# A change to a kernel

A Trainium2 kernel in raw Bass. Each change is traced through the code before it is run; then its result is given, and at the end why.

## The inputs

From the reference program:

~~~python
D_MODEL = 1024
BATCH = 1
SEQ = 512
DEPTH = 2
N_MIXERS = 3
EXPAND = 2
D_INNER = EXPAND * D_MODEL
GLA_HEADS = 4
GLA_DK = D_MODEL // GLA_HEADS
GLA_DV = D_INNER // GLA_HEADS
GLA_RANK = 16
GLA_GATE_NORM = 16.0
GLA_CHUNK = 64
DSA_HEADS = 16
DSA_HEAD_DIM = D_INNER // DSA_HEADS
IDX_HEADS = 8
IDX_DIM = 64
TOPK_MAX = 256
Q_BLOCK = 128
ATTN_SCALE = DSA_HEAD_DIM ** -0.5
INDEX_SCALE = (IDX_HEADS ** -0.5) * (IDX_DIM ** -0.5)
CONV_WIDTH = 31
ROPE_THETA = 500000.0
DSA_ROT_DIM = DSA_HEAD_DIM // 4
IDX_ROT_DIM = IDX_DIM // 4
PLE_DIM = 256
ALPHA = (2 * DEPTH) ** 0.25
BETA = (8 * DEPTH) ** -0.25
NORM_EPS = 1e-5
GLA_IN = 2 * GLA_HEADS * GLA_DK + 2 * D_INNER + GLA_RANK
DSA_IN = 2 * D_INNER + 2 * DSA_HEAD_DIM + IDX_HEADS * IDX_DIM + IDX_DIM + IDX_HEADS
CONV_IN = 3 * D_INNER
DEPTH_2 = 1
N_GROUPS = 5
HEAD_DIM = 64
GROUP_HEADS = 4
GROUP_W = GROUP_HEADS * HEAD_DIM
MIX_W = N_GROUPS * GROUP_W
N_MEM = 256
CHUNK = 128
CONV_K = 4
RWKV_DECAY_RANK = 16
EPS = 1e-6
def setup_inputs(seed=0):
    out = dict(first_inputs(seed))
    for name, value in second_inputs(seed + 1).items():
        if name != "x":
            out[name + "_2"] = value
    return out
def setup_inputs(seed=0):
    import zlib
    import numpy as np
    out = dict(_drawn_inputs(seed))
    spreads = {}
    factors = {'gla_b_a': 5.111,
     'gla_gn_g': 8.0,
     'sgu_norm_g_2': 24.543,
     'sgu_b_2': 11.357,
     'fox_q_g_2': 8.0,
     'fox_k_g_2': 8.0,
     'mlstm_conv_b_2': 24.234,
     'mlstm_i_b_2': 64.0,
     'mlstm_f_b_2': 39.76,
     'rwkv_w2_2': 7.352,
     'rwkv_a0_2': 6.832,
     'rwkv_k_k_2': 200.0,
     'rwkv_k_a_2': 3.127,
     'rwkv_ln_g_2': 9.198,
     'mem_norm_g_2': 8.0,
     'mem_q_g_2': 8.0,
     'mem_k_g_2': 8.0,
     'mlstm_out_g_2': 6.084}
    for name, (base, spread) in spreads.items():
        noise = np.random.default_rng([zlib.crc32(name.encode()), seed]).standard_normal(out[name].shape)
        drawn = base * np.exp(spread * noise) if base else spread * noise
        out[name] = jnp.asarray(drawn.astype(out[name].dtype))
    for name, factor in factors.items():
        out[name] = (out[name] * factor).astype(out[name].dtype)
    return out
~~~

## The kernel

This version passes the check below. Parts that the changes do not touch are left out, as marked.

~~~python
from contextlib import ExitStack
import numpy as np
import concourse.bass as bass
from concourse import mybir
from concourse.alu_op_type import AluOpType as ALU
F32 = mybir.dt.float32
F32R = mybir.dt.float32r
I32 = mybir.dt.int32
U32 = mybir.dt.uint32
ACT = mybir.ActivationFunctionType
AX = mybir.AxisListType.X
P = 128
T = 512
NT = T // P
D = 1024
KD = D // P
DI = 2048
KI = DI // P
COLS = 512
SEMAPHORES = 140
CHUNK = 256
RING = 2
# ... lines 23 to 26 left out
GLA_HEADS, GLA_DK, GLA_DV, GLA_RANK, GLA_CHUNK, GATE_NORM = 4, 256, 512, 16, 64, 16.0
NCH = T // GLA_CHUNK
# ... lines 29 to 32 left out
        self.past = {}
# ... lines 34 to 49 left out
    def add(self, name, n):
        self.count[name] += n
        return n
# ... lines 53 to 59 left out
class Program:
# ... lines 61 to 63 left out
        self.sem = Semaphores(nc, self.ctx)
    def sb(self, stack, name, shape, dtype=F32, side="left"):
        return stack.enter_context(self.nc.sbuf_tensor(name, shape, dtype, side=side))
# ... lines 67 to 70 left out
    def make_ring(self, sb):
        self.ring_at = self.address()
        self.w_high = sb("w_high", [P, RING, KD, CHUNK], F32R)
        self.w_low = sb("w_low", [P, RING, KD, CHUNK], F32R)
        self.w_ring = sb("w_ring", [P, RING, KD, CHUNK], F32)
        self.w_landed = [self.ctx.enter_context(self.nc.semaphore(f"w_landed{i}")) for i in range(RING)]
        self.w_high_made, self.w_low_made = (self.ctx.enter_context(self.nc.semaphore(n)) for n in ("w_high_made", "w_low_made"))
        self.landed_count = [0] * RING
        self.chunks = []
        self.splits = []
        self.chunk_used = []
        self.loaded = self.highs = self.lows = 0
        self.load_limit = 0
    def add_chunk(self, w, ranges, row=0, split=True, most=D):
# ... lines 85 to 98 stand in the diff
            for row in range(0, w.shape[0], most):
                self.add_chunk(w, [(c, min(c + CHUNK, b))], row, split, most)
        return first
    def release(self, name):
        self.chunk_used.append((self.sem[name], self.sem.count[name]))
# ... lines 104 to 110 stand in the diff
                    if split >= self.highs:
                        break
                    sp.wait_ge(self.w_low_made, split + 1)
                else:
                    if n - RING >= len(self.chunk_used):
# ... lines 116 to 123 stand in the diff
            i, n = self.highs, self.splits[self.highs]
            _, k, cols, _, landed = self.chunks[n]
            act.wait_ge(self.w_landed[n % RING], landed)
# ... lines 127 to 149 stand in the diff
        (lhs_high, lhs_low), (rhs_high, rhs_low) = lhs, rhs
        self.product(out, lhs_high, rhs_high, first, False)
        self.product(out, lhs_high, rhs_low, False, False)
        return self.product(out, lhs_low, rhs_high, False, last)
def to_feature_major_pe(g, pe, before, src, nk, nt, banks):
    nc, turned = g.nc, "turned"
    sem, past, add = g.sem, g.sem.past, g.sem.add
    done = ["turned_by_act", "turned_by_dve"]
# ... lines 158 to 166 left out
    sem, past, add = g.sem, g.sem.past, g.sem.add
# ... lines 168 to 172 left out
    sem, past, add = g.sem, g.sem.past, g.sem.add
    for k in range(1, nk, 2):
        dve.wait_ge(sem["turned"], past["turned"] + seen + k + 1)
        src = g.ps[:, banks[k % len(banks)], 0:n]
# ... lines 177 to 181 left out
def columns(parts, k, cols=slice(None)):
    return [part[:, k, cols] for part in parts]
def split_feature_major_pe(g, pe, before, src, nk, nt, banks, ks=None):
    sem, past, add = g.sem, g.sem.past, g.sem.add
# ... lines 186 to 192 left out
def split_feature_major_act(g, act, before, dst, nk, banks, scale=None, ks=None):
    sem, past, add = g.sem, g.sem.past, g.sem.add
# ... lines 195 to 198 left out
def split_feature_major_dve(g, dve, before, dst, nk, banks, scale=None, ks=None):
    sem, past, add = g.sem, g.sem.past, g.sem.add
# ... lines 201 to 206 left out
    nc, t, ps = g.nc, g.t, g.ps
    NFQ = HALF + IDX_HALF
    sem, past, count, add = g.sem, g.sem.past, g.sem.count, g.sem.add
# ... lines 210 to 222 left out
        both = g.sb(stack, "both", [P, 2, NT, NFQ])
# ... lines 224 to 333 left out
def phase_gla(g, mix_a, mix_b, gT, first):
    nc, t = g.nc, g.t
    sem, past, count, add = g.sem, g.sem.past, g.sem.count, g.sem.add
    NF = GLA_HEADS * GLA_DK // P
    DT = GLA_DK // P
    C = GLA_CHUNK
    AHEAD = NT - 1
    with ExitStack() as stack:
# ... lines 342 to 358 left out
        sq = qT[:, 0, :]
# ... lines 360 to 365 left out
        ps = g.ps
        HALVES = COLS // CHUNK
# ... lines 368 to 671 left out
    g.sem.end_phase(barrier=False)
def turn_token_tile_pe(g, pe, seen, src, j, banks):
    sem, past, add = g.sem, g.sem.past, g.sem.add
    for half, bank in enumerate(banks):
# ... lines 676 to 680 left out
    sem, past, add = g.sem, g.sem.past, g.sem.add
    for half, bank in enumerate(banks):
# ... lines 683 to 686 left out
    sem, past, add = g.sem, g.sem.past, g.sem.add
    for half, bank in enumerate(banks):
        dve.wait_ge(sem["turned_high"], past["turned_high"] + seen + half + 1)
        at = slice(half * KD // 2, (half + 1) * KD // 2), slice(j * P, (j + 1) * P)
        g.nc.vector.tensor_tensor(dst[1][:, at[0], at[1]], g.ps[:, bank, :].rearrange("p (k t) -> p k t", t=P), dst[0][:, at[0], at[1]].bitcast(F32),
                                  ALU.subtract).then_inc(sem["turned_low"], add("turned_low", 1))
def phase_post(g, layer, gT, first, then_norm, gT_at):
    nc, t = g.nc, g.t
    sem, past, count, add = g.sem, g.sem.past, g.sem.count, g.sem.add
    NH = D // COLS
    KP = 2
    HALVES = COLS // CHUNK
    LAST = NH * HALVES - 1
    ps = g.ps
# ... lines 701 to 876 left out
                dve.wait_ge(sem["x_back"], past["x_back"] + 16)
# ... lines 878 to 959 left out
                sp.dma_start(x[:], x_from).then_inc(sem["x_back"], add("x_back", 16))
# ... lines 961 to 968 left out
    g.sem.end_phase(barrier=False)
# ... lines 970 to 981 left out
def phase_dsa(g, qT, zT, gT, first):
    nc, t, ps = g.nc, g.t, g.ps
    sem, past, count, add = g.sem, g.sem.past, g.sem.count, g.sem.add
    IT = IDX_HEADS * IDX_DIM // P
    with ExitStack() as stack:
# ... lines 987 to 1017 left out
        if block:
# ... lines 1019 to 1050 left out
                def project(n, ks=range(KD)):
                    if n % PER == 0 and 0 in ks:
                        chunk[0] = g.chunk(pe, c_heads + n // PER)
                    w = chunk[0]
                    if 0 not in ks:
                        pass
                    elif n < 2:
                        pe.wait_ge(sem["kiT_ready" if n == 0 else "wi_copied"], past["kiT_ready" if n == 0 else "wi_copied"] + 1)
                    else:
                        b = n - 2
                        done = "q_copied" if b < DSA_HEADS else "z_gated"
                        pe.wait_ge(sem[done], past[done] + b % DSA_HEADS + 1)
                    for k in ks:
                        ins = g.split_product(ps[:, 6 + n % 2, :], columns(w, k, slice(n % PER * P, (n % PER + 1) * P)), columns(g.xT, k), k == 0, k == KD - 1)
                    if KD - 1 not in ks:
                        return
                    ins.then_inc(sem["head_ready"], add("head_ready", 1))
                    if n % PER == PER - 1:
                        g.release("head_ready")
# ... lines 1070 to 1124 left out
            def _(act):
# ... lines 1126 to 1146 left out
                def project(n):
                    h = n % DSA_HEADS
                    act.wait_ge(sem["head_ready"], past["head_ready"] + n + 1)
                    src = ps[:, 6 + n % 2, :]
                    if n < DSA_HEADS:
                        nc.scalar.activation(qT[:, h, :], src, ACT.Copy).then_inc(sem["q_copied"], add("q_copied", 1))
                    elif h < n_silu:
                        nc.scalar.activation(zT[:, h, :], src, ACT.Silu).then_inc(sem["z_gated"], add("z_gated", 1))
                    else:
                        nc.scalar.activation(zT[:, h, :], src, ACT.Tanh, scale=0.5).then_inc(sem["z_tanh"], add("z_tanh", 1))
                    if n % PER == PER - 1:
                        g.split_high(act, c_heads + n // PER + 1 + RING)
# ... lines 1159 to 1170 left out
                def exps(h):
                    for j in range(NT):
# ... lines 1173 to 1175 left out
                        row = prob[:, h % 2, j, 0:(j + 1) * P]
# ... lines 1177 to 1198 left out
            def _(dve):
# ... lines 1200 to 1227 left out
                def project(n):
                    h = n - DSA_HEADS
                    dve.wait_ge(sem["z_tanh"], past["z_tanh"] + h - n_silu + 1)
                    nc.vector.scalar_tensor_tensor(out=zT[:, h, :], in0=zT[:, h, :], scalar=1.0, in1=ps[:, 6 + n % 2, :],
                                                   op0=ALU.add, op1=ALU.mult).then_inc(sem["z_gated"], add("z_gated", 1))
# ... lines 1233 to 1273 left out
                def normalise(h):
# ... lines 1275 to 1279 left out
                    for j in range(NT):
# ... lines 1281 to 1283 left out
                        row = prob[:, h % 2, j, 0:(j + 1) * P]
# ... lines 1285 to 1311 left out
            def _(pool):
# ... lines 1313 to 1328 left out
                def project(n):
                    if n % PER == PER - 1:
                        g.split_low(pool, c_heads + n // PER + 1 + RING)
# ... lines 1332 to 1350 left out
    g.sem.end_phase(barrier=False)
GH, HD = 4, 64
GW = GH * HD
N_MEM = 256
MT = N_MEM // P
# ... lines 1356 to 1361 left out
D0 = C0 + 5 * GW + 2 * GH
M0 = D0 + 4 * GW + 2 * RANK2
# ... lines 1364 to 1369 stand in the diff
                           (D0 + GW, D0 + GW + RANK2), (D0 + 3 * GW + RANK2, D0 + 3 * GW + 2 * RANK2)],
                 "zA": [(A0 + 2 * GW, B0)], "zB": [(B0 + 3 * GW + GH, C0)],
# ... lines 1372 to 1375 left out
def phase_project(g, s, first):
    nc, t, ps = g.nc, g.t, g.ps
    sem, past, count, add = g.sem, g.sem.past, g.sem.count, g.sem.add
# ... lines 1379 to 1381 left out
    tiles = []
    def tok(c, col, width, engine, what):
        tiles.extend((w2[c], col, width, j, engine, what) for j in range(NT))
    def fm(c, col, n, engine, what, width=P):
# ... lines 1386 to 1408 left out
    with ExitStack() as stack:
        per = D // T
# ... lines 1411 to 1417 left out
        sq = [s.mixT[:, 4 * MT + half, :].rearrange("p (a d) -> p a d", d=GW) for half in range(2)]
        ss = s.head_ss
# ... lines 1420 to 1422 left out
        if block:
# ... lines 1424 to 1458 left out
            def _(act):
# ... lines 1460 to 1486 left out
                last = 0
                for i, (c, col, width, j, engine, what) in enumerate(tiles):
                    if c != last:
                        g.split_high(act, c_in + c + RING)
                        last = c
# ... lines 1492 to 1596 left out
def phase_heads(g, s):
    nc, t, ps = g.nc, g.t, g.ps
    sem, past, count, add = g.sem, g.sem.past, g.sem.count, g.sem.add
    with ExitStack() as stack:
        ksq = s.mixT[:, 0, :].rearrange("p (j d) -> p j d", j=MT)
        ss = g.sb(stack, "mem_ss", [P, MT * GH])
# ... lines 1603 to 1681 left out
    sem, add = g.sem, g.sem.add
# ... lines 1683 to 1687 left out
    sem, past, add = g.sem, g.sem.past, g.sem.add
    for i in range(2):
        dve.wait_ge(sem["y_turned"], past["y_turned"] + i + 1)
        g.nc.vector.tensor_tensor(s.mixT[:, mix_tile + i, :], g.ps[:, banks[i], :], s.zT[:, z_tile + i, :], ALU.mult).then_inc(sem["y_gated"], add("y_gated", 1))
def phase_fox(g, s):
    nc, t, ps = g.nc, g.t, g.ps
    sem, past, count, add = g.sem, g.sem.past, g.sem.count, g.sem.add
# ... lines 1695 to 1808 left out
def phase_mem(g, s):
    nc, t, ps = g.nc, g.t, g.ps
    sem, past, count, add = g.sem, g.sem.past, g.sem.count, g.sem.add
    PAIRS = GH // 2
# ... lines 1813 to 1942 left out
def phase_mlstm(g, s):
    nc, t, ps = g.nc, g.t, g.ps
    sem, past, count, add = g.sem, g.sem.past, g.sem.count, g.sem.add
    PAIRS = GH // 2
    with ExitStack() as stack:
# ... lines 1948 to 1953 left out
        y, sq = (g.room[:, 2, 2 * i:2 * i + 2, :].rearrange("p a (b d) -> p (a b) d", d=GW) for i in range(2))
        ss = g.sb(stack, "mlstm_ss", [P, NT * GH])
# ... lines 1956 to 2022 left out
                act.wait_ge(sem["before"], past["before"] + 1)
# ... lines 2024 to 2081 left out
                    nc.vector.tensor_tensor(s.decay[:], s.log_decay[:], s.decay[:], ALU.subtract).then_inc(sem["before"], add("before", 1))
# ... lines 2083 to 2132 left out
def phase_rwkv(g, s, w_out):
    nc, t, ps = g.nc, g.t, g.ps
    sem, past, count, add = g.sem, g.sem.past, g.sem.count, g.sem.add
    C = 64
    PAIRS = GH // 2
    LEVELS = 6
    with ExitStack() as stack:
        new = lambda name, shape: g.sb(stack, name, shape)
        shifted = s.shifted
        LT = new("LT", [P, NT, GH, P])
        RBT = new("RBT", [P, NT, GH, P])
        ar = new("ar", [P, PAIRS, NT, 2, P])
        bt = new("bt", [P, PAIRS, T])
        kt = new("kt", [P, PAIRS, T])
        end_decay = s.end_decay
        tok = new("rwkv_tok", [P, 4, NT, GW])
        bonus = new("bonus", [P, NT, GH])
        WT = new("WT", [P, PAIRS, T])
        U = new("U", [P, NT, GW])
# ... lines 2152 to 2170 stand in the diff
        with nc.Block("rwkv_prep", no_gpsimd_drain=True) as block:
            @block.vector
            def _(dve):
                tiles = lambda x: x.rearrange("p a (j t) -> p a j t", j=NT)
                for i in range(PAIRS):
                    nc.vector.tensor_tensor(ar[:, i, :, 0, :], tiles(s.kk[:])[:, i], tiles(s.decay[:])[:, i], ALU.mult).then_inc(sem["at"], add("at", 1))
                for i in range(PAIRS):
                    nc.vector.tensor_tensor(ar[:, i, :, 1, :], tiles(r_)[:, i], tiles(s.decay_at[:])[:, i], ALU.mult).then_inc(sem["rt"], add("rt", 1))
                dve.wait_ge(sem["at"], past["at"] + PAIRS)
                nc.vector.tensor_tensor(s.kk[:], s.kk[:], s.a_gate[:], ALU.mult).then_inc(sem["b_made"], add("b_made", 1))
                dve.wait_ge(sem["b_made"], past["b_made"] + 1)
                nc.vector.tensor_tensor(bt[:], s.kk[:], s.grow[:], ALU.mult).then_inc(sem["bt"], add("bt", 1))
                nc.vector.tensor_tensor(kt[:], k_, s.grow[:], ALU.mult).then_inc(sem["kt"], add("kt", 1))
                dve.wait_ge(sem["bt"], past["bt"] + 1)
# ... lines 2185 to 2198 left out
            def _(pe):
# ... lines 2200 to 2203 left out
                for n, which in enumerate(which for which in order for _ in range(NT // 2)):
# ... lines 2205 to 2209 left out
                    elif which == 3:
                        pe.wait_ge(sem["at"], past["at"] + PAIRS)
                    for j in (2 * j2, 2 * j2 + 1):
                        for i in range(PAIRS):
                            src = (hats[0][:, i, j * P:(j + 1) * P], hats[1][:, i, j * P:(j + 1) * P], v_[:, i, j * P:(j + 1) * P], ar[:, i, j, 0, :])[which]
                            at = (j - 2 * j2) * GW + i * P
                            ins = nc.tensor.transpose(ps[:, 4 + n % 4, at:at + P], src, g.ident[:])
                    ins.then_inc(sem["tok_turned"], add("tok_turned", 1))
            @block.sync
# ... lines 2219 to 2226 stand in the diff
            @block.tensor
            def _(pe):
                for j in range(NT):
                    tile = slice(j * P, (j + 1) * P)
                    for a, x in enumerate((bt, kt)):
# ... lines 2232 to 2259 left out
                    ins.then_inc(sem["X_ready"], add("X_ready", 1))
# ... lines 2261 to 2276 left out
                for j in range(NT):
# ... lines 2278 to 2281 left out
                    for h in range(GH):
                        rows = slice((h % 2) * HD, (h % 2 + 1) * HD)
                        at = (h // 2) * T + j * P
# ... lines 2285 to 2288 left out
                    ins.then_inc(sem["Mv_ready"], add("Mv_ready", 1))
                for j in range(NT):
                    pe.wait_ge(sem["Mv_copied"], past["Mv_copied"] + j + 1)
                    for h in range(GH):
                        ins = g.product(ps[:, 4 + j // 2, (j % 2) * GW + h * HD:(j % 2) * GW + (h + 1) * HD], TiT[:, j, h, :], sa[:, j, h * HD:(h + 1) * HD])
# ... lines 2294 to 2312 stand in the diff
                    if c:
                        pe.wait_ge(sem["state_new"], past["state_new"] + PAIRS * c)
                    for h in range(GH):
                        rows = slice((h % 2) * HD, (h % 2 + 1) * HD)
                        ins = g.product(ps[toks, h % 2, (h // 2) * HD:(h // 2 + 1) * HD], WT[rows, h // 2, c * C:(c + 1) * C], state[rows, c, h // 2, :])
                    ins.then_inc(sem["WS_ready"], add("WS_ready", 1))
# ... lines 2319 to 2358 stand in the diff
                        act.wait_ge(sem["X_ready"], past["X_ready"] + n + 1)
                        if m > 1:
                            act.wait_ge(sem["YT_ready"], past["YT_ready"] + n - NT + 1)
                        nc.scalar.activation(X[:, j], ps[:, n % 2, :].rearrange("p (h t) -> p h t", h=GH), ACT.Copy).then_inc(sem["X_copied"], add("X_copied", 1))
                act.wait_ge(sem["WT_ready"], past["WT_ready"] + NT)
                for i in range(PAIRS):
                    nc.scalar.activation(WT[:, i, :], ps[:, i, :], ACT.Copy).then_inc(sem["WT_copied"], add("WT_copied", 1))
                for j in range(NT):
                    act.wait_ge(sem["Mv_ready"], past["Mv_ready"] + j - j % 2 + 2)
                    nc.scalar.activation(sa[:, j, :], ps[:, 2 + j // 2, (j % 2) * GW:(j % 2 + 1) * GW], ACT.Copy).then_inc(sem["Mv_copied"], add("Mv_copied", 1))
# ... lines 2369 to 2391 stand in the diff
                    nc.gpsimd.tensor_tensor(s.mix_parts[1][:, tiles, :], s.mixT[:, tiles, :], s.mix_parts[0][:, tiles, :].bitcast(F32), ALU.subtract).then_inc(sem["mix_low"], add("mix_low", 1))
                pool.wait_ge(sem["U_ready"], past["U_ready"] + NT)
                g.split_low(pool)
            @block.vector
            def _(dve):
                for j in range(NT):
                    for a, dsts in enumerate(((LT, RBT), (MTt, RKT))):
                        for i in range(PAIRS):
# ... lines 2400 to 2402 left out
                            for w, (dst, mask) in enumerate(zip(dsts, (g.after64, g.not_before64))):
                                nc.vector.tensor_tensor(dst[:, j, 2 * i:2 * i + 2, :], both[:, :, w, :],
                                                                              mask[:].unsqueeze(1).to_broadcast([P, 2, P]), ALU.mult).then_inc(sem["pair_masked"], add("pair_masked", 1))
# ... lines 2406 to 2419 left out
                        dve.wait_ge(sem["X_ready"], past["X_ready"] + n - 1)
# ... lines 2421 to 2424 left out
                for n in range(total):
# ... lines 2426 to 2428 left out
                    if m < LEVELS - 1:
# ... lines 2430 to 2434 left out
                        nc.vector.tensor_tensor(Ti[:, j], Ti[:, j], ps[:, 2 + n % 2, :].rearrange("p (h t) -> p h t", h=GH), ALU.subtract).then_inc(sem["Ti_new"], add("Ti_new", 1))
                    dve.wait_ge(sem["YT_ready"], past["YT_ready"] + n + 1)
                    if n >= NT:
                        dve.wait_ge(sem["TiT_new"], past["TiT_new"] + n - NT + 1)
# ... lines 2439 to 2494 stand in the diff
                out_tiles = g.out[0].rearrange("(j p) d -> p j d", p=P)
                for n in range(D // COLS):
                    for j in range(NT):
                        sp.wait_ge(sem["out_added"], past["out_added"] + n * NT + j + 1)
                        sp.dma_start(out_tiles[:, j, n * COLS:(n + 1) * COLS], x_back[:, j, n * COLS:(n + 1) * COLS]).then_inc(sem["out_landed"], add("out_landed", 16))
                sp.wait_ge(sem["out_landed"], past["out_landed"] + 16 * NT * (D // COLS))
        g.sem.end_phase()
def second_block(g, first):
# ... lines 2503 to 2505 left out
    with ExitStack() as kept:
        new = lambda name, shape: g.sb(kept, name, shape)
        mix_at = g.address()
        s.mixT = new("mixT", [P, MIX_TILES, T])
# ... lines 2510 to 2513 left out
        with ExitStack() as raw:
# ... lines 2515 to 2517 left out
            with ExitStack() as mid:
                new = lambda name, shape: g.sb(mid, name, shape)
# ... lines 2520 to 2551 left out
def build(nc, t, out, upto=99, dump=None):
    g = Program(nc, t, out)
    with g.ctx:
# ... lines 2555 to 2559 left out
        g.ident, g.ones, g.not_before, g.after, g.same64, g.not_before64, g.after64 = (sb(name, [P, P]) for name in names)
        g.keep_state = sb("keep_state", [P, T])
        g.cols = sb("cols", [P, P])
# ... lines 2563 to 2570 left out
        g.ps = g.ctx.enter_context(nc.psum_tensor("ps", [P, 8, COLS], F32))
        g.vec_rows, at = [], {}
        row = 0
        def vec(name, view, width=P):
# ... lines 2575 to 2613 left out
        post_first.append(g.add_chunks(t["dsa_w_out"][0], 0, D))
        g.add_chunks(t["ple_gate_w"][1], 0, D)
        second_first = len(g.chunks)
        for name in SECOND_CHUNKS:
# ... lines 2618 to 2624 stand in the diff
        with ExitStack() as stack:
            mix_at = g.address()
            mix_a, mix_b = (g.sb(stack, f"mix_{n}", [P, KI, T]) for n in "ab")
            gT = [g.alias(f"gT_{part}", [P, KI, T], F32R, mix_at + 4 * KI * T * i) for i, part in enumerate(("high", "low"))]
# ... lines 2629 to 2660 left out
~~~

## The check

Each version is built for the chip and then run in the instruction-level simulator with its race detector on. The run must end, and the outputs must be finite and agree with the reference within bounds. A version can fail by a data race, a semaphore race, a deadlock, NaN or inf, wrong values, a read of memory that it has not written, or a refusal by the build. The simulator fills memory that was never written with NaN and refuses most reads of bytes that still belong to an earlier tile.

## Change 1, to the kernel above

~~~diff
--- before.py
+++ after.py
@@ -85,14 +85,26 @@
         rows = min(most, w.shape[0] - row)
         sources, at = [], 0
         for a, b in ranges:
-            sources.append((w[row:row + rows, a:b].rearrange("(k p) n -> p k n", p=P), at, b - a))
+            sources.append((w[row:row + rows, a:b].rearrange("(k p) n -> p k n", p=P), 0, rows // P, at, b - a))
             at += b - a
+        return self.add_sources(sources, rows // P, at, split)
+    def add_sources(self, sources, k, cols, split=True):
         n = len(self.chunks)
         self.landed_count[n % RING] += 16 * len(sources)
-        self.chunks.append((sources, rows // P, at, len(self.splits) if split else None, self.landed_count[n % RING]))
+        self.chunks.append((sources, k, cols, len(self.splits) if split else None, self.landed_count[n % RING]))
         if split:
             self.splits.append(n)
         return n
+    def add_rows(self, w, tiles, a, b):
+        sources, at = [], 0
+        for first, last in tiles:
+            sources.append((w[first * P:last * P, a:b].rearrange("(k p) n -> p k n", p=P), at, at + last - first, 0, b - a))
+            at += last - first
+        return self.add_sources(sources, at, b - a)
+    def slot(self, ring, i, k, cols):
+        if cols <= CHUNK:
+            return ring[:, i, 0:k, 0:cols]
+        return ring[:, i].rearrange("p (a b) n -> p a (b n)", b=cols // CHUNK)[:, 0:k, :]
     def add_chunks(self, w, a, b, split=True, most=D):
         first = len(self.chunks)
         for c in range(a, b, CHUNK):
@@ -104,7 +116,7 @@
     def load_chunks(self, sp, upto=None):
         upto = min(len(self.chunk_used) + 2 * RING, self.load_limit, len(self.chunks) if upto is None else upto)
         for n in range(self.loaded, upto):
-            sources, k, _, _, _ = self.chunks[n]
+            sources, k, width, _, _ = self.chunks[n]
             if n >= RING:
                 split = self.chunks[n - RING][3]
                 if split is not None:
@@ -116,8 +128,8 @@
                         break
                     used, products = self.chunk_used[n - RING]
                     sp.wait_ge(used, products)
-            for src, at, cols in sources:
-                sp.dma_start(self.w_ring[:, n % RING, 0:k, at:at + cols], src).then_inc(self.w_landed[n % RING], 16)
+            for src, k0, k1, at, cols in sources:
+                sp.dma_start(self.slot(self.w_ring, n % RING, k, width)[:, k0:k1, at:at + cols], src).then_inc(self.w_landed[n % RING], 16)
             self.loaded = n + 1
     def split_high(self, act, upto):
         while self.highs < len(self.splits) and self.splits[self.highs] < min(upto, self.load_limit):
@@ -127,23 +139,23 @@
             if i >= RING:
                 used, products = self.chunk_used[self.splits[i - RING]]
                 act.wait_ge(used, products)
-            self.nc.scalar.activation(self.w_high[:, i % RING, 0:k, 0:cols], self.w_ring[:, n % RING, 0:k, 0:cols], ACT.Copy).then_inc(self.w_high_made, 1)
+            self.nc.scalar.activation(self.slot(self.w_high, i % RING, k, cols), self.slot(self.w_ring, n % RING, k, cols), ACT.Copy).then_inc(self.w_high_made, 1)
             self.highs += 1
     def split_low(self, pool, upto=None):
         while self.lows < self.highs and (upto is None or self.splits[self.lows] < upto):
             i, n = self.lows, self.splits[self.lows]
             _, k, cols, _, _ = self.chunks[n]
             pool.wait_ge(self.w_high_made, i + 1)
-            self.nc.gpsimd.tensor_tensor(self.w_low[:, i % RING, 0:k, 0:cols], self.w_ring[:, n % RING, 0:k, 0:cols],
-                                         self.w_high[:, i % RING, 0:k, 0:cols].bitcast(F32), ALU.subtract).then_inc(self.w_low_made, 1)
+            self.nc.gpsimd.tensor_tensor(self.slot(self.w_low, i % RING, k, cols), self.slot(self.w_ring, n % RING, k, cols),
+                                         self.slot(self.w_high, i % RING, k, cols).bitcast(F32), ALU.subtract).then_inc(self.w_low_made, 1)
             self.lows += 1
     def chunk(self, pe, n):
         _, k, cols, split, landed = self.chunks[n]
         if split is None:
             pe.wait_ge(self.w_landed[n % RING], landed)
-            return self.w_ring[:, n % RING, 0:k, 0:cols]
+            return self.slot(self.w_ring, n % RING, k, cols)
         pe.wait_ge(self.w_low_made, split + 1)
-        return [w[:, split % RING, 0:k, 0:cols] for w in (self.w_high, self.w_low)]
+        return [self.slot(w, split % RING, k, cols) for w in (self.w_high, self.w_low)]
     def product(self, out, lhs, rhs, first=True, last=True, check=True):
         return self.nc.tensor.matmul(out, lhs, rhs, start=first, stop=last, skip_group_check=not check)
     def split_product(self, out, lhs, rhs, first, last):
@@ -1364,6 +1376,7 @@
 IN2 = M0 + 2 * GW
 GATES = 3 * GH
 MIX_TILES = 5 * GW // P
+OWN_TILES = (6, 7)
 SECOND_CHUNKS = {"uA": [(A0, A0 + GW)], "vA": [(A0 + GW, A0 + 2 * GW)],
                  "qB": [(B0, B0 + GW)], "kB": [(B0 + GW, B0 + 2 * GW)], "qM": [(M0, M0 + GW)], "vB": [(B0 + 2 * GW, B0 + 3 * GW)],
                  "small": [(B0 + 3 * GW, B0 + 3 * GW + GH), (C0 + 3 * GW + GH, C0 + 3 * GW + 2 * GH), (C0 + 3 * GW, C0 + 3 * GW + GH),
@@ -2152,19 +2165,26 @@
         sa = new("sa", [P, NT, GW])
         state = new("rwkv_state", [P, NCH + 1, PAIRS, C])
         MTt = new("MTt", [P, NT, GH, P])
+        RKT = new("RKT", [P, NT, GH, P])
         rooms = [g.room[:, i, h * NT:(h + 1) * NT].rearrange("p j (h t) -> p j h t", t=P) for i in range(2) for h in range(2)]
         first_slot = g.chunks[w_out][3] % RING
-        Ti, RKT = rooms[first_slot], rooms[1 - first_slot]
-        Cm, TiT = rooms[2 + first_slot][:, 0:2], rooms[3 - first_slot]
+        Ti, TiT = rooms[1 - first_slot], rooms[3 - first_slot]
+        Cm = bt[:].rearrange("p a (h t) -> p a h t", h=GH)
+        bonus_v = MTt[:].rearrange("p j h t -> p (j h t)")[:, 0:NT * GW].rearrange("p (j d) -> p j d", j=NT)
         ss = new("rwkv_ss", [P, NT * GH])
         flat = lambda x, i: x[:].rearrange("p j h t -> p (j h t)")[:, i * PAIRS * T:(i + 1) * PAIRS * T].rearrange("p (a t) -> p a t", a=PAIRS)
         hats = flat(MTt, 0), flat(MTt, 1)
         X = shifted[:, 0:4, :].rearrange("p a (h t) -> p a h t", h=GH)
         y = U
         x_back = shifted[:].rearrange("p (j a) t -> p j (a t)", j=NT)
-        HALF_TILES = MIX_TILES // 2
-        OWN = (6, 7)
+        OWN = OWN_TILES
         early = (slice(0, 3), slice(3, 6), slice(8, 10))
+        early_tiles = [k for k in range(MIX_TILES) if k not in OWN]
+        early_units = [(c, j) for c in range(D // CHUNK) for j in range(NT)]
+        early_bank = lambda u: 6 + u % 2
+        first_early = range(NCH)
+        own_units = [(n, j) for n in range(D // COLS) for j in range(NT)]
+        own_bank = lambda u: (0, 1, 2, 3, 6, 7, 4, 5)[u]
         r_, k_, v_, z_ = (shifted[:, PAIRS * i:PAIRS * (i + 1), :] for i in range(4))
         ch = lambda x: x.rearrange("p a (c i) -> p a c i", i=C)
         order = (2, 3, 0, 1)
@@ -2219,8 +2239,7 @@
             def _(sp):
                 g.load_chunks(sp)
         g.sem.end_phase()
-        y_in = lambda j: ps[:, 4 + 2 * (j // 2):6 + 2 * (j // 2), (j % 2) * P:(j % 2 + 1) * P].rearrange("p b (i d) -> p b i d", d=HD)
-        by_parity = lambda x: x.rearrange("p (i b d) -> p b i d", b=2, d=HD)
+        y_in = lambda j: ps[:, 4 + j // 2, (j % 2) * GW:(j % 2 + 1) * GW]
         g.load_limit = len(g.chunks)
         doubled = NT * (LEVELS - 1)
         with nc.Block("rwkv", no_gpsimd_drain=True) as block:
@@ -2294,19 +2313,36 @@
                     ins.then_inc(sem["U_ready"], add("U_ready", 1))
                 pe.wait_ge(sem["WT_copied"], past["WT_copied"] + PAIRS)
                 pe.wait_ge(sem["U_copied"], past["U_copied"] + NT)
-                outputs = [(j, h) for j in range(NT) for h in range(GH)]
+                outputs = [(j, h) for j in range(NT) for h in (0, 2, 1, 3)]
                 def output(j, h):
                     cols = slice(h * HD, (h + 1) * HD)
                     rows = slice((h % 2) * HD, (h % 2 + 1) * HD)
-                    bank = 4 + 2 * (j // 2) + h % 2
-                    at = slice(((j % 2) * PAIRS + h // 2) * HD, ((j % 2) * PAIRS + h // 2 + 1) * HD)
+                    bank = 4 + j // 2
+                    at = slice((j % 2) * GW + h * HD, (j % 2) * GW + (h + 1) * HD)
                     g.product(ps[:, bank, at], RKT[:, j, h, :], tok[:, 2, j, cols], True, False, check=False)
                     g.product(ps[:, bank, at], RBT[:, j, h, :], sa[:, j, cols], False, False, check=False)
                     for half in range(2):
                         out = slice(half * C, (half + 1) * C)
                         ins = g.product(ps[out, bank, at], ar[rows, h // 2, j, 1, out], state[rows, 2 * j + half, h // 2, :], False, half == 1, check=False)
-                    if h == GH - 1:
+                    if h == 3:
                         ins.then_inc(sem["y_ready"], add("y_ready", 1))
+                chunk = [None]
+                def early_out(u):
+                    c, j = early_units[u]
+                    if j == 0:
+                        chunk[0] = g.chunk(pe, w_out + c)
+                    if u == 0:
+                        pe.wait_ge(sem["mix_low"], past["mix_low"] + len(early))
+                    if u < 2:
+                        pe.wait_ge(sem["U_copied"], past["U_copied"] + NT)
+                    else:
+                        pe.wait_ge(sem["early_added"], past["early_added"] + u - 1)
+                    for i, k in enumerate(early_tiles):
+                        ins = g.split_product(ps[:, early_bank(u), 0:CHUNK], columns(s.mix_parts, k, slice(j * P, (j + 1) * P)), columns(chunk[0], i),
+                                              i == 0, i == len(early_tiles) - 1)
+                    ins.then_inc(sem["early_ready"], add("early_ready", 1))
+                    if j == NT - 1:
+                        g.release("early_ready")
                 for c in range(NCH):
                     j, b = c // 2, c % 2
                     toks = slice(b * C, (b + 1) * C)
@@ -2319,40 +2355,39 @@
                     place = [(slice(h * HD, (h + 1) * HD), ps[(h % 2) * HD:(h % 2 + 1) * HD, 2 + h // 2, 0:C]) for h in range(GH)]
                     for cols, out in place:
                         g.product(out, tok[toks, 1, j, cols], tok[toks, 2, j, cols], True, False, check=False)
-                    for n in range(2 * (c - 2), 2 * (c - 1)):
-                        if n >= 0:
-                            output(*outputs[n])
-                    pe.wait_ge(sem["sa_ready"], past["sa_ready"] + 2 * c + 2)
+                    early_out(first_early[c])
+                    pe.wait_ge(sem["sa_ready"], past["sa_ready"] + c + 1)
                     for cols, out in place:
                         ins = g.product(out, tok[toks, 0, j, cols], sa[toks, j, cols], False, True, check=False)
                     ins.then_inc(sem["S_ready"], add("S_ready", 1))
-                for n in range(2 * (NCH - 2), len(outputs)):
+                    for n in range(2 * (c - 1), 2 * c):
+                        if n >= 0:
+                            output(*outputs[n])
+                early_out(NCH)
+                early_out(NCH + 1)
+                pe.wait_ge(sem["early_added"], past["early_added"] + NCH + 1)
+                for n in range(2 * (NCH - 1), len(outputs)):
                     output(*outputs[n])
-                def project(n, c, tiles, done):
-                    w = g.chunk(pe, w_out + 2 * n + c)
-                    for j in range(NT):
-                        for k in tiles:
-                            ins = g.split_product(ps[:, n * CHUNK // COLS * NT + j, n % 2 * CHUNK:(n % 2 + 1) * CHUNK],
-                                                  columns(s.mix_parts, k, slice(j * P, (j + 1) * P)), columns(w, k - c * HALF_TILES), k == 0, done and k == tiles[-1] and c == 1)
-                        if done:
-                            ins.then_inc(sem["out_part"], add("out_part", 1))
-                    if done:
-                        g.release("out_part")
-                halves = [[k for k in range(MIX_TILES) if k // HALF_TILES == c] for c in range(2)]
-                pe.wait_ge(sem["state_new"], past["state_new"] + PAIRS * NCH)
-                pe.wait_ge(sem["mix_low"], past["mix_low"] + 2)
-                project(0, 0, halves[0], True)
-                pe.wait_ge(sem["mix_low"], past["mix_low"] + len(early))
-                project(0, 1, [k for k in halves[1] if k not in OWN], False)
+                for u in range(NCH + 2, len(early_units)):
+                    early_out(u)
                 pe.wait_ge(sem["y_final"], past["y_final"] + NT)
                 to_gated(g, pe, y, [4, 5])
+                w = g.chunk(pe, w_out + D // CHUNK)
+                pe.wait_ge(sem["state_new"], past["state_new"] + PAIRS * NCH)
+                pe.wait_ge(sem["early_added"], past["early_added"] + len(early_units))
+                pe.wait_ge(sem["y_gated"], past["y_gated"] + len(OWN))
                 pe.wait_ge(sem["own_low"], past["own_low"] + len(OWN))
-                project(0, 1, OWN, True)
-                for n in range(1, D // CHUNK):
-                    for c in range(2):
-                        project(n, c, halves[c], True)
+                for u, (n, j) in enumerate(own_units):
+                    for i, k in enumerate(OWN):
+                        ins = g.split_product(ps[:, own_bank(u), :], columns(s.mix_parts, k, slice(j * P, (j + 1) * P)), columns(w, i, slice(n * COLS, (n + 1) * COLS)),
+                                              i == 0, i == len(OWN) - 1)
+                    ins.then_inc(sem["own_ready"], add("own_ready", 1))
+                g.release("own_ready")
             @block.scalar
             def _(act):
+                g.split_high(act, w_out + 1)
+                for tiles in early:
+                    nc.scalar.activation(s.mix_parts[0][:, tiles, :], s.mixT[:, tiles, :], ACT.Copy).then_inc(sem["mix_high"], add("mix_high", 1))
                 for m in range(1, LEVELS):
                     for j in range(NT):
                         n = NT * (m - 1) + j
@@ -2369,23 +2404,23 @@
                 for j in range(NT):
                     act.wait_ge(sem["U_ready"], past["U_ready"] + j - j % 2 + 2)
                     nc.scalar.activation(U[:, j, :], ps[:, 4 + j // 2, (j % 2) * GW:(j % 2 + 1) * GW], ACT.Copy).then_inc(sem["U_copied"], add("U_copied", 1))
-                g.split_high(act, w_out + 1)
-                for tiles in early:
-                    nc.scalar.activation(s.mix_parts[0][:, tiles, :], s.mixT[:, tiles, :], ACT.Copy).then_inc(sem["mix_high"], add("mix_high", 1))
-                for j in range(NT):
+                g.split_high(act, w_out + 3)
+                def y_squares(j):
                     act.wait_ge(sem["y_ready"], past["y_ready"] + j - j % 2 + 2)
-                    sq = RBT[:, j, 0:2, :].rearrange("p h t -> p (h t)").rearrange("p (i b d) -> p b i d", b=2, d=HD)
-                    nc.scalar.activation(sq, y_in(j), ACT.Square).then_inc(sem["y_sq"], add("y_sq", 1))
+                    nc.scalar.activation(RBT[:, j, 0:2, :].rearrange("p h t -> p (h t)"), y_in(j), ACT.Square).then_inc(sem["y_sq"], add("y_sq", 1))
+                y_squares(0)
+                y_squares(1)
+                g.split_high(act, w_out + 4)
+                y_squares(2)
+                y_squares(3)
                 act.wait_ge(sem["y_mean_sq"], past["y_mean_sq"] + 1)
                 nc.scalar.activation(ss[:], ss[:], ACT.Sqrt).then_inc(sem["y_root"], add("y_root", 1))
-                g.split_high(act, w_out + 2)
+                g.split_high(act, len(g.chunks))
                 for i, k in enumerate(OWN):
                     act.wait_ge(sem["y_gated"], past["y_gated"] + i + 1)
                     nc.scalar.activation(s.mix_parts[0][:, k, :], s.mixT[:, k, :], ACT.Copy).then_inc(sem["own_high"], add("own_high", 1))
-                g.split_high(act, len(g.chunks))
             @block.gpsimd
             def _(pool):
-                pool.wait_ge(sem["X_ready"], past["X_ready"] + doubled)
                 g.split_low(pool, w_out + 1)
                 for i, tiles in enumerate(early):
                     pool.wait_ge(sem["mix_high"], past["mix_high"] + i + 1)
@@ -2439,56 +2474,75 @@
                     else:
                         dve.wait_ge(sem["TiT_init"], past["TiT_init"] + NT)
                     nc.vector.tensor_tensor(TiT[:, j], TiT[:, j], ps[:, 4 + n % 2, :].rearrange("p (h t) -> p h t", h=GH), ALU.subtract).then_inc(sem["TiT_new"], add("TiT_new", 1))
+                heads = lambda x: x.rearrange("p (h d) -> p h d", d=HD)
+                dve.wait_ge(sem["Mv_ready"], past["Mv_ready"] + NT)
+                for j in range(NT):
+                    nc.vector.tensor_tensor(heads(bonus_v[:, j, :]), heads(tok[:, 2, j, :]), bonus[:, j, :].unsqueeze(2).to_broadcast([P, GH, HD]), ALU.mult).then_inc(sem["bonus_v"], add("bonus_v", 1))
+                dve.wait_ge(sem["x_back"], past["x_back"] + 16)
+                def early_added(u):
+                    c, j = early_units[u]
+                    cols = slice(c * CHUNK, (c + 1) * CHUNK)
+                    dve.wait_ge(sem["early_ready"], past["early_ready"] + u + 1)
+                    nc.vector.tensor_tensor(x_back[:, j, cols], x_back[:, j, cols], ps[:, early_bank(u), 0:CHUNK], ALU.add).then_inc(sem["early_added"], add("early_added", 1))
+                by_pair = lambda x, odd: x.rearrange("p (i b d) -> p b i d", b=2, d=HD)[:, odd]
                 for c in range(NCH):
                     j, b = c // 2, c % 2
                     toks = slice(b * C, (b + 1) * C)
                     dve.wait_ge(sem["WS_ready"], past["WS_ready"] + c + 1)
                     dve.wait_ge(sem["U_copied"], past["U_copied"] + NT)
                     for odd in range(2):
-                        nc.vector.scalar_tensor_tensor(out=by_parity(sa[toks, j, :])[:, odd], scalar=-1.0, in1=by_parity(U[toks, j, :])[:, odd],
-                                                                          in0=ps[toks, odd, 0:PAIRS * HD].rearrange("p (i d) -> p i d", d=HD),
-                                                                          op0=ALU.mult, op1=ALU.subtract).then_inc(sem["sa_ready"], add("sa_ready", 1))
+                        ins = nc.vector.scalar_tensor_tensor(out=by_pair(sa[toks, j, :], odd), scalar=-1.0, in1=by_pair(U[toks, j, :], odd),
+                                                             in0=ps[toks, odd, 0:PAIRS * HD].rearrange("p (i d) -> p i d", d=HD),
+                                                             op0=ALU.mult, op1=ALU.subtract)
+                    ins.then_inc(sem["sa_ready"], add("sa_ready", 1))
                     dve.wait_ge(sem["S_ready"], past["S_ready"] + c + 1)
                     if c:
                         dve.wait_ge(sem["state_new"], past["state_new"] + PAIRS * c)
                     for i in range(PAIRS):
                         nc.vector.scalar_tensor_tensor(out=state[:, c + 1, i, :], in0=state[:, c, i, :], scalar=end_decay[:, i, c:c + 1],
                                                                            in1=ps[:, 2 + i, 0:C], op0=ALU.mult, op1=ALU.add).then_inc(sem["state_new"], add("state_new", 1))
+                    early_added(first_early[c])
                 for j in range(NT):
                     dve.wait_ge(sem["y_sq"], past["y_sq"] + j + 1)
                     sq = RBT[:, j, 0:2, :].rearrange("p h t -> p (h t)")
                     nc.vector.tensor_reduce(ss[:, j * GH:(j + 1) * GH], sq.rearrange("p (h d) -> p h d", d=HD), AX, ALU.add).then_inc(sem["y_sums"], add("y_sums", 1))
+                    if j == 0:
+                        early_added(NCH)
+                    elif j == 1:
+                        early_added(NCH + 1)
                 dve.wait_ge(sem["y_sums"], past["y_sums"] + NT)
                 nc.vector.tensor_scalar(ss[:], ss[:], 1.0 / HD, RMS_EPS, ALU.mult, ALU.add).then_inc(sem["y_mean_sq"], add("y_mean_sq", 1))
+                early_added(10)
                 dve.wait_ge(sem["y_root"], past["y_root"] + 1)
                 nc.vector.reciprocal(ss[:], ss[:]).then_inc(sem["y_rstd"], add("y_rstd", 1))
                 dve.wait_ge(sem["y_rstd"], past["y_rstd"] + 1)
-                heads = lambda x: x.rearrange("p (h d) -> p h d", d=HD)
-                n = 0
                 for j in range(NT):
-                    nc.vector.tensor_tensor(by_parity(y[:, j, :]), y_in(j),
-                                                              ss[:, j * GH:(j + 1) * GH].rearrange("p (i b) -> p b i", b=2).unsqueeze(3).to_broadcast([P, 2, PAIRS, HD]), ALU.mult).then_inc(sem["y_steps"], add("y_steps", 1))
-                    nc.vector.tensor_tensor(heads(sa[:, j, :]), heads(tok[:, 2, j, :]), bonus[:, j, :].unsqueeze(2).to_broadcast([P, GH, HD]), ALU.mult).then_inc(sem["y_steps"], add("y_steps", 1))
+                    nc.vector.tensor_tensor(heads(y[:, j, :]), heads(y_in(j)), ss[:, j * GH:(j + 1) * GH].unsqueeze(2).to_broadcast([P, GH, HD]), ALU.mult).then_inc(sem["y_steps"], add("y_steps", 1))
+                early_added(11)
                 for j in range(NT):
-                    dve.wait_ge(sem["y_steps"], past["y_steps"] + 2 * j + 2)
+                    dve.wait_ge(sem["y_steps"], past["y_steps"] + j + 1)
                     nc.vector.tensor_tensor(y[:, j, :], y[:, j, :], s.gains[:, 6, :], ALU.mult).then_inc(sem["y_gain"], add("y_gain", 1))
+                early_added(12)
+                dve.wait_ge(sem["bonus_v"], past["bonus_v"] + NT)
                 for j in range(NT):
                     dve.wait_ge(sem["y_gain"], past["y_gain"] + j + 1)
-                    nc.vector.tensor_tensor(y[:, j, :], y[:, j, :], sa[:, j, :], ALU.add).then_inc(sem["y_final"], add("y_final", 1))
+                    nc.vector.tensor_tensor(y[:, j, :], y[:, j, :], bonus_v[:, j, :], ALU.add).then_inc(sem["y_final"], add("y_final", 1))
+                for u in range(13, len(early_units)):
+                    early_added(u)
                 for i, k in enumerate(OWN):
                     dve.wait_ge(sem["y_turned"], past["y_turned"] + i + 1)
                     nc.vector.tensor_tensor(s.mixT[:, k, :], ps[:, 4 + i, :], s.zD[:, i, :], ALU.mult).then_inc(sem["y_gated"], add("y_gated", 1))
                 for i, k in enumerate(OWN):
                     dve.wait_ge(sem["own_high"], past["own_high"] + i + 1)
                     nc.vector.tensor_tensor(s.mix_parts[1][:, k, :], s.mixT[:, k, :], s.mix_parts[0][:, k, :].bitcast(F32), ALU.subtract).then_inc(sem["own_low"], add("own_low", 1))
-                dve.wait_ge(sem["x_back"], past["x_back"] + 16)
-                for n in range(D // COLS):
-                    for j in range(NT):
-                        cols = slice(n * COLS, (n + 1) * COLS)
-                        dve.wait_ge(sem["out_part"], past["out_part"] + 2 * NT * (COLS // CHUNK * (n + 1) - 1) + NT + j + 1)
-                        nc.vector.tensor_tensor(x_back[:, j, cols], x_back[:, j, cols], ps[:, n * NT + j, :], ALU.add).then_inc(sem["out_added"], add("out_added", 1))
+                dve.wait_ge(sem["early_added"], past["early_added"] + len(early_units))
+                for u, (n, j) in enumerate(own_units):
+                    cols = slice(n * COLS, (n + 1) * COLS)
+                    dve.wait_ge(sem["own_ready"], past["own_ready"] + u + 1)
+                    nc.vector.tensor_tensor(x_back[:, j, cols], x_back[:, j, cols], ps[:, own_bank(u), :], ALU.add).then_inc(sem["out_added"], add("out_added", 1))
             @block.sync
             def _(sp):
+                g.load_chunks(sp, w_out + RING + 1)
                 sp.wait_ge(sem["YT_ready"], past["YT_ready"] + doubled)
                 sp.dma_start(x_back, g.x_dram).then_inc(sem["x_back"], add("x_back", 16))
                 g.load_chunks(sp)
@@ -2618,7 +2672,9 @@
             g.add_chunk(t["w_in_2"][0], SECOND_CHUNKS[name])
         g.add_chunks(t["mem_w_kv_2"][0], 0, 2 * GW, split=False)
         g.load_limit = len(g.chunks)
-        g.add_chunks(t["w_out_2"][0], 0, D, most=MIX_TILES // 2 * P)
+        for a in range(0, D, CHUNK):
+            g.add_rows(t["w_out_2"][0], [(0, OWN_TILES[0]), (OWN_TILES[-1] + 1, MIX_TILES)], a, a + CHUNK)
+        g.add_rows(t["w_out_2"][0], [(OWN_TILES[0], OWN_TILES[-1] + 1)], 0, D)
         phase_load(g)
         g.main = ExitStack()
         g.block = g.main.enter_context(nc.Block("main", no_gpsimd_drain=True))
~~~

### Trace

**Step 1. The hunks in order.**
- `add_chunk`/`add_sources`/`add_rows`/`slot`: a source is now `(src, k0, k1, at, cols)`; wide chunks view a ring slot `[P,8,256]` as `[P,k,cols]`.
- `load_chunks`, `split_high`, `split_low`, `chunk`: use `slot` for `w_ring`, `w_high`, `w_low`.
- `OWN_TILES = (6, 7)`.
- rwkv tensors: `RKT` gets its own memory; `Ti` moves to room `1-first_slot`, `TiT` stays in `3-first_slot`; `Cm` lies on `bt`, `bonus_v` on `MTt`; lists of units and banks.
- `y_in`: banks 4 and 5 only.
- PE: outputs in banks 4/5, `early_out` in banks 6/7, own product in all eight.
- ACT: first split and early `mix_high` at block start; later splits spread out.
- Pool: the `X_ready` wait goes.
- DVE: `bonus_v`, early adds, one `sa_ready` per chunk, own adds.
- SP: a `load_chunks` up to `w_out + RING + 1` ahead of the `YT_ready` wait.
- build: `w_out_2` as four chunks of 8 tiles x 256, and one of 2 tiles x 1024.

**Step 2. Chunk shapes.** For a width of 256, `slot` gives `ring[:, i, 0:k, 0:256]`. For 1024, `"p (a b) n -> p a (b n)"` with b = 4 turns `[P,8,256]` into `[P,2,1024]`, contiguous, 2048 floats, exactly one slot. `add_rows` with tiles (0,6),(8,10) gives k ranges 0:6 and 6:8, two DMAs, landed +32. `early_tiles` is [0,1,2,3,4,5,8,9], and `columns(chunk[0], i)` uses i = 0..7, so the weight rows match. The last chunk has rows 6..7 and `columns(w, i, slice(n*512,(n+1)*512))`. Old chunks get k0 = 0, k1 = `rows // P`. The shapes agree.

**Step 3. Does the early split write land on a live room?** A room holds 4*512 = 2048 floats, a slot's size. The old placement kept `Ti` and `Cm` on the first slot; ACT's split came only after the U copies, and the removed wait `pool.wait_ge(sem["X_ready"], past["X_ready"] + doubled)` stood ahead of Pool's. Now neither room of the first slot is named: `Ti, TiT = rooms[1 - first_slot], rooms[3 - first_slot]`. The second slot's high comes after ACT has waited for `U_ready` = 4, and its low after Pool's `pool.wait_ge(sem["U_ready"], past["U_ready"] + NT)`. PE reads `TiT` last for U, and matmuls complete in program order. Those lines cover both rooms, provided the base of `g.room` is `ring_at`, which is left out.

**Step 4. `Cm` on `bt`.** `bt` is `[P,2,512]`, the view `[P,2,4,128]`, two entries as before. PE reads `bt` in the pair products of all four tiles. The printed DVE code masks every pair of every j before its doubling loop. The line that first writes `Cm` is left out, so only its position after that loop speaks for it. `kt` is untouched.

**Step 5. `bonus_v` on `MTt`.** It uses 1024 of 2048 floats. Does PE still read `MTt`? The M·v product signals `Mv_ready`; DVE waits for NT before the first write. Outputs read `RKT`, `RBT`, `ar`, none of them there. `bonus_v` is read after `dve.wait_ge(sem["bonus_v"], past["bonus_v"] + NT)`. This closes.

**Step 6. Loads.** SP loads w_out and w_out+1 after the `chunk_used` entries of the two unsplit kv chunks. w_out+2 waits for the low of w_out, which needs only ACT and Pool at their block starts. Then come `YT_ready`, `x_back`, w_out+3 (low of w_out+1) and w_out+4 (low of w_out+2). The scalar body is traced before sync, so `self.highs` is already advanced and no `break` cuts the loop. No cycle here.

**Step 7. The state loop by hand.**
c = 0: WS, first products, `early_out(0)` waits `mix_low` 3 and `U_copied` 4, `sa_ready` 1, `S_ready` 1; no outputs. DVE adds unit 0.
c = 1: `state_new` 2, `early_out(1)`, then outputs 0 and 1 (j = 0), reading states 0 and 1, both present.
c = 4: `early_out(4)` needs chunk w_out+1 (ACT's split after the U copies) and `early_added` 3, which DVE gives in trip 2. Outputs 6,7 finish j = 1, so `y_ready` is 2.
c = 7: unit 7, outputs 12,13 read states 6 and 7; the wait for 14 covers them.
Outputs at c use j = (c-1)//2, at most state 2j+1 ≤ c. Correct.

**Step 8. Deadlock after the loop.** Unit 8 needs w_out+2's high, for which ACT waits on `early_ready` 4 (unit 3). Unit 9 needs `early_added` 8. PE then waits for 9: DVE gives it after `y_sq` 1, whose ACT square needs `y_ready` 2, reached in trip 4. Outputs 14,15 give `y_ready` 4. ACT's split of w_out+3 needs unit 7, already done, so squares 2 and 3 follow. Unit 10 needs 9 adds, unit 11 needs 10 (given at j = 1), unit 12 needs 11 (`early_added(10)` after the mean), unit 13 needs 12 (after the root), unit 14 needs 13, unit 15 needs 14. The add of unit 12 needs only unit 12. The own chunk's high waits for unit 11. Everything advances.

**Step 9. PSUM banks.** Units alternate 6/7, and unit u waits for the add of u-2. U in 4/5 is copied before any output. ACT squares j = 0,1 in bank 4 while PE writes bank 5. DVE's `y_in` reads end before `y_final`, and PE turns y after it. The own product waits for `state_new` 16, `early_added` 16 and `y_gated` 2, freeing 0-3, 6/7, 4/5.

**Step 10. Row tiles.** The old output put odd heads in another bank; now h = 2 (rows 0-63) and h = 1 (rows 64-127) write bank 4. The Trainium skill (PSUM page) calls simultaneous writes from different row tiles into one bank × quadrant a collision. Between them stand `RKT[:, j, h, :]` and `RBT[:, j, h, :]`, full 128-row products occupying both row groups. Two half-row matmuls from different rows are never neighbours in that bank. The full products separate them, though this is a thinner margin than before. `start=True` comes only after the earlier head's group is complete, so cleared bits harm nothing.

**Step 11. One `sa_ready` for two writes.** The first `scalar_tensor_tensor` has no increment. The Trainium skill says VectorE is strict FIFO. The second's completion therefore covers the first. PE's threshold c+1 matches the new count.

**Step 12. `x_back`.** Early adds start after `x_back` 16; own adds wait for all 16 `early_added`, so the read-after-write is covered. Output DMAs wait on `out_added` in the same (n, j) order as `own_units`.

**Step 13. What stays open.** `RKT` adds 4*4*128*4 = 8192 bytes per partition; the total cannot be formed. The early copies now write `s.mix_parts` at block start, and its placement is left out. mixT tiles 0-5, 8, 9 come from earlier phases. The names `early_ready`, `early_added`, `own_ready`, `bonus_v` draw on 140 semaphores while `out_part` leaves; the allocation is left out.

**Step 14. Weighing.** No printed line yields a fault. The riskiest new access is the write of w_out's parts into the first ring slot at block start, closed by `Ti, TiT = rooms[1 - first_slot], rooms[3 - first_slot]`. Residual risks, in order: an overlap of `mix_parts` or the row-tile sharing (race), then space. The forecast is a pass.

Verdict before the run: it passes the check (chance of passing: 71 in 100).

### Result

The version passed the check. It also gave the right result on a Trainium2 chip.

## Why change 1 passed

A near version failed with a data race:

~~~text
PsumBankConflict: PSUM bank conflict (core 0): PE WRITE(ps) and the earlier PE WRITE(ps) both use PSUM bank 4, partitions 0-31, and nothing orders them: the earlier instruction is PE instruction #8144 and engine PE is only synchronized with PE instructions through #8109. PSUM collision: two Tensor Engine matmuls from different row tiles (stationary operands at SBUF partitions 0 and 64, tiling mode 64x64) write the same PSUM bank quadrant (partitions 0-63 and 0-63) without ordering. The PE array runs different row tiles of one tiling mode concurrently; on trn2 this is NRT error 1004 (PSUM_COLLISION) at 4 or more fp32 columns per matmul and silently wrong sums at 1-2 columns.
[cut]
~~~

From that version to this one:

~~~diff
--- before.py
+++ after.py
@@ -2314,5 +2314,5 @@
                 pe.wait_ge(sem["WT_copied"], past["WT_copied"] + PAIRS)
                 pe.wait_ge(sem["U_copied"], past["U_copied"] + NT)
-                outputs = [(j, h) for j in range(NT) for h in range(GH)]
+                outputs = [(j, h) for j in range(NT) for h in (0, 2, 1, 3)]
                 def output(j, h):
                     cols = slice(h * HD, (h + 1) * HD)
@@ -2325,5 +2325,5 @@
                         out = slice(half * C, (half + 1) * C)
                         ins = g.product(ps[out, bank, at], ar[rows, h // 2, j, 1, out], state[rows, 2 * j + half, h // 2, :], False, half == 1, check=False)
-                    if h == GH - 1:
+                    if h == 3:
                         ins.then_inc(sem["y_ready"], add("y_ready", 1))
                 chunk = [None]
@@ -2364,7 +2364,10 @@
                         if n >= 0:
                             output(*outputs[n])
+                early_out(NCH)
+                early_out(NCH + 1)
+                pe.wait_ge(sem["early_added"], past["early_added"] + NCH + 1)
                 for n in range(2 * (NCH - 1), len(outputs)):
                     output(*outputs[n])
-                for u in range(len(first_early), len(early_units)):
+                for u in range(NCH + 2, len(early_units)):
                     early_out(u)
                 pe.wait_ge(sem["y_final"], past["y_final"] + NT)
@@ -2504,6 +2507,8 @@
                     sq = RBT[:, j, 0:2, :].rearrange("p h t -> p (h t)")
                     nc.vector.tensor_reduce(ss[:, j * GH:(j + 1) * GH], sq.rearrange("p (h d) -> p h d", d=HD), AX, ALU.add).then_inc(sem["y_sums"], add("y_sums", 1))
-                    if j < 2:
-                        early_added(len(first_early) + j)
+                    if j == 0:
+                        early_added(NCH)
+                    elif j == 1:
+                        early_added(NCH + 1)
                 dve.wait_ge(sem["y_sums"], past["y_sums"] + NT)
                 nc.vector.tensor_scalar(ss[:], ss[:], 1.0 / HD, RMS_EPS, ALU.mult, ALU.add).then_inc(sem["y_mean_sq"], add("y_mean_sq", 1))
~~~

The delicate place is bank 4/5 of `output`. Its state products use 64-row operands at `rows`, starting at partition 0 or 64 by `h % 2`, and now both parities write one bank.

The rule is from the message and the PSUM page: unordered TensorE writes from different row tiles of one tiling mode into one bank quadrant collide. The near version issued heads 0,1,2,3, two per trip, so both row tiles shared a trip with no wait between. Likely its pair is heads 0 and 1, with PE synchronized only through #8109. The `RKT` and `RBT` products stood between the heads there too, and the checker did not count them as order.

`for h in (0, 2, 1, 3)` puts one parity in each trip. Between trips PE waits for `sa_ready`, which DVE gives only after the next `WS_ready`, issued by PE after the previous trip's outputs. For outputs 12,13 against 14,15 no such trip follows. `early_out(NCH)` and the wait for `early_added` `NCH + 1` = 9 do it: unit 8's add follows `early_ready` 9, issued after 12,13.

The kernel before the change put odd heads in another bank with `4 + 2 * (j // 2) + h % 2`. This version ran correctly on the chip; the near version's chip run is not run.

The trace in hindsight. The forecast was right. On the deciding risk its cause was wrong. Step 10 saw the row tiles but closed with "The full products separate them". The near version had the same full products and was refused; the order comes from one parity per trip and the waits between trips, with `early_added` 9 before outputs 14,15. Step 8 traced that wait only for deadlock, and its counts hold: unit 8 gives 9, `y_sq` 1 needs `y_ready` 2, reached in trip 4. Step 14 therefore named a lesser access as the riskiest.

The remaining recounted numbers stand. Steps 3, 4 and 13 leaned on left-out lines (base of `g.room`, first write of `Cm`, space, `mix_parts`, semaphores); the pass settles that none of these fails the check.

To carry over. When matmuls of one tiling mode with operands at SBUF partitions 0 and 64 are moved into one PSUM bank quadrant, find at each switch of row tile a wait or an explicit drain that covers the earlier write's completion; full-array matmuls in between did not count as order for this checker.
